# A change to a kernel

A Trainium2 kernel in Tile. Each change is traced through the code before it is run; then its result is given, and at the end why.

## The inputs

From the reference program:

~~~python
D_MODEL = 1024
BATCH = 1
SEQ = 2048
DEPTH = 1
CONV_WIDTH = D_MODEL // 2
CONV_K = 3
RWKV_WIDTH = D_MODEL - CONV_WIDTH
HEAD_SIZE = 64
RWKV_HEADS = RWKV_WIDTH // HEAD_SIZE
D_DECAY_LORA = 64
D_AAA_LORA = 64
D_GATE_LORA = 128
D_FF = -(-8 * D_MODEL // (3 * 256)) * 256
N_MOD = 6
DEEPNORM_ALPHA = (2.0 * DEPTH) ** 0.25
DEEPNORM_BETA = (8.0 * DEPTH) ** -0.25
LN_EPS = 1e-5
GN_EPS = 64e-5
N_CONV_COLS = 3 * CONV_WIDTH
N_SHIFT_COLS = 3 * RWKV_WIDTH + D_DECAY_LORA + D_AAA_LORA + D_GATE_LORA
N_IN_COLS = N_CONV_COLS + N_SHIFT_COLS
kernel_name = "hymba_conv_rwkv7_deepnorm_adaln"
_drawn_inputs = setup_inputs
def setup_inputs(seed: int = 0) -> dict:
    key = jax.random.key(seed)
    ks = jax.random.split(key, 24)
    def nrm(k, shape, scale):
        return jax.random.normal(k, shape, jnp.float32) * scale
    L, D = DEPTH, D_MODEL
    return {
        "x": nrm(ks[0], (BATCH, SEQ, D), 1.0),
        "c": nrm(ks[1], (BATCH, D), 1.0),
        "w_mod": nrm(ks[2], (L, D, N_MOD * D), 0.1 * D ** -0.5),
        "b_mod": nrm(ks[3], (L, N_MOD * D), 0.02),
        "w_in": nrm(ks[4], (L, D, N_IN_COLS), D ** -0.5),
        "conv_w": nrm(ks[5], (L, CONV_K, CONV_WIDTH), CONV_K ** -0.5),
        "mu_shift": jax.random.uniform(ks[6], (L, N_SHIFT_COLS), jnp.float32),
        "w0": jax.random.uniform(ks[7], (L, RWKV_WIDTH), jnp.float32, -5.0, -1.0),
        "w_decay_up": nrm(ks[8], (L, D_DECAY_LORA, RWKV_WIDTH), 0.1 * D_DECAY_LORA ** -0.5),
        "a0": nrm(ks[9], (L, RWKV_WIDTH), 0.1),
        "a_up": nrm(ks[10], (L, D_AAA_LORA, RWKV_WIDTH), 0.1 * D_AAA_LORA ** -0.5),
        "g_up": nrm(ks[11], (L, D_GATE_LORA, RWKV_WIDTH), D_GATE_LORA ** -0.5),
        "k_k": 0.85 + nrm(ks[12], (L, RWKV_WIDTH), 0.02),
        "k_a": 1.0 + nrm(ks[13], (L, RWKV_WIDTH), 0.02),
        "r_k": nrm(ks[14], (L, RWKV_HEADS, HEAD_SIZE), 0.1),
        "lnx_g": 1.0 + nrm(ks[15], (L, RWKV_WIDTH), 0.02),
        "lnx_b": nrm(ks[16], (L, RWKV_WIDTH), 0.02),
        "w_out": nrm(ks[17], (L, D, D), DEEPNORM_BETA * D ** -0.5),
        "ln1_g": 1.0 + nrm(ks[18], (L, D), 0.02),
        "ln1_b": nrm(ks[19], (L, D), 0.02),
        "w_ffn_in": nrm(ks[20], (L, D, 2 * D_FF), D ** -0.5),
        "w_ffn_out": nrm(ks[21], (L, D_FF, D), DEEPNORM_BETA * D_FF ** -0.5),
        "ln2_g": 1.0 + nrm(ks[22], (L, D), 0.02),
        "ln2_b": nrm(ks[23], (L, D), 0.02),
    }
def setup_inputs(seed=0):
    import zlib
    import numpy as np
    out = dict(_drawn_inputs(seed))
    spreads = {}
    factors = {'w_decay_up': 8.0,
     'a0': 7.069,
     'a_up': 7.212,
     'k_k': 32.986,
     'k_a': 8.0,
     'lnx_g': 23.344,
     'lnx_b': 24.348,
     'ln1_g': 2.793,
     'ln1_b': 2.72,
     'ln2_g': 7.95,
     'ln2_b': 8.219}
    for name, (base, spread) in spreads.items():
        noise = np.random.default_rng([zlib.crc32(name.encode()), seed]).standard_normal(out[name].shape)
        drawn = base * np.exp(spread * noise) if base else spread * noise
        out[name] = __import__('jax').numpy.asarray(drawn.astype(out[name].dtype))
    for name, factor in factors.items():
        out[name] = (out[name] * factor).astype(out[name].dtype)
    return out
~~~

## The kernel

This version passes the check below. Parts that the changes do not touch are left out, as marked.

~~~python
import collections
import functools
import itertools
import math
from contextlib import ExitStack, contextmanager
import concourse.bass as bass
import concourse.tile as tile
from concourse import mybir
from concourse._compat import with_exitstack
F32 = mybir.dt.float32
F32R = mybir.dt.float32r
AF = mybir.ActivationFunctionType
ALU = mybir.AluOpType
AX = mybir.AxisListType
PSUM = bass.MemoryType.PSUM
DRAM = bass.MemoryType.DRAM
P = 128
D = 1024
KT = D // P
S = 2048
DFF = 2816
FT = DFF // P
FK = FT // 2
FFS = [k + h * FK for k in range(FK) for h in range(2)]
NQ = 4
QT = S // NQ
C = 64
NC_Q = QT // C
NHP = 4
HB = 16
HT = 1024
MMB, RBB = 3, 2
ORDER = (
    ("u0", "u1", "c0", "c1", "u2", "u3", "c2", "c3"),
    ("u0", "u1", "c0", "c1", "u2", "u3", "c2", "c3", "f0", "o0"),
    ("u0", "u1", "c0", "c1", "u2", "u3", "c2", "c3"),
    ("u0", "u1", "c0", "u2", "u3", "c1", "c2", "c3", "o1", "o2"),
)
PE_K = (8, 2, 2, 2, 2, 2, 2, 2)
WARM = 13
AT = 8
AHEAD = 3
LAST = 4
D_M = 2.3
D_M0 = 0.0
D_N, D_H = 9.0, 2.7
D_SS, D_B, D_SC, D_EV, D_W, D_CH, D_PT, D_G = 2.09, 7.34, 4.73, 1.5, 2.2, 1.3, 12.0, 3.34
D_ST, D_NS, D_TR, D_GH = 1.1, 13.0, 2.0, 15.0
D_RB = 3.0
MM = 0.216
ALPHA = 2.0 ** 0.25
LN_EPS = 1e-5
GN_EPS = 64e-5
KAPPA = 0.5 * math.exp(-0.5)
V_W0, V_A0, V_KK, V_KA, V_RK, V_LG, V_LB = 0, 4, 8, 12, 16, 20, 24
V_MU = 28
V_CW = 42
V_LN1G, V_LN1B = 54, 62
V_BMOD = 70
NV = 118
K_ID, K_BLK, K_STRICT, K_INCL, K_ID64, K_RST = 0, 128, 256, 320, 384, 512
NK = 1024
HEADS = slice(0, 64), slice(64, 128)
class Interleave:
    def __init__(self):
        self.now, self.tasks, self.banks = 0.0, [], [0.0] * RBB
    def free(self, n=1):
        return lambda: sorted(self.banks)[n - 1] <= self.now
    def take(self, n=1, lag=None):
        self.banks = sorted(sorted(self.banks)[n:] + [self.now + (D_RB if lag is None else lag)] * n)
    def spawn(self, task, lasting=False):
        self.tasks.append([self.now, None, task, lasting])
    def side(self):
        for t in self.tasks:
            if t[0] <= self.now and (t[1] is None or t[1]()):
                try:
                    cost, wait, *cond = next(t[2])
                except StopIteration:
                    self.tasks.remove(t)
                    return True
                self.now += cost
                t[0], t[1] = self.now + wait, cond[0] if cond else None
                return True
        return False
    def __call__(self, stream, last=True):
        more = True
        while more or any(last or not t[3] for t in self.tasks):
            if self.side():
                continue
            cost = next(stream, 0) if more else None
            if cost == 0:
                more = False
            elif cost is not None:
                self.now += cost
            elif self.tasks and not self.side():
                self.now = min(t for t in [t[0] for t in self.tasks] + self.banks if t > self.now)
@with_exitstack
def kernel_body(
    ctx: ExitStack,
    tc: tile.TileContext,
    xT: bass.AP,
    x: bass.AP,
    cT: bass.AP,
    wmod1: bass.AP,
    wmod2: bass.AP,
    vec: bass.AP,
    win: bass.AP,
    wup: bass.AP,
    gup: bass.AP,
    wout: bass.AP,
    wfi: bass.AP,
    wfo: bass.AP,
    rows: bass.AP,
    cst: bass.AP,
    ginit: bass.AP,
    out: bass.AP,
    dbg=None,
):
    nc = tc.nc
    act, dve, pool, pe = nc.scalar, nc.vector, nc.gpsimd, nc.tensor
    load = nc.sync.dma_start
    const = ctx.enter_context(tc.tile_pool(name="const", bufs=1))
    dram = ctx.enter_context(tc.tile_pool(name="dram", bufs=1, space=DRAM))
    psum = ctx.enter_context(tc.tile_pool(name="psum", bufs=1, space=PSUM))
    yT = dram.tile([KT, P, S], F32, name="yT")
    h2d = dram.tile([KT, P, S], F32, name="h2d")
    xhd = dram.tile([S, D], F32, name="xhd")
    gtd = dram.tile([D], F32, name="gtd")
    fd = dram.tile([S // HT, 7, FK, P, 512], F32, name="fd")
    vecs = const.tile([P, NV], F32, name="vecs")
    load(out=vecs, in_=vec)
    cs = const.tile([P, KT], F32, name="cs")
    load(out=cs, in_=cT)
    kst = const.tile([P, NK], F32, name="kst")
    ident = kst[:, K_ID:K_ID + P]
    blk = kst[:, K_BLK:K_BLK + P]
    strict, incl, id64 = (kst[:, k:k + C].unsqueeze(1).to_broadcast([P, NC_Q, C])
                          for k in (K_STRICT, K_INCL, K_ID64))
    rst = kst[:, K_RST:K_RST + QT]
    ones = const.tile([P, P], F32, name="ones")
    dve.memset(ones, 1.0)
    nhalf = const.tile([P, 16], F32, name="nhalf")
    dve.memset(nhalf, -0.5)
    pmod = const.tile([P, 40], F32, name="pmod")
    sh1, sc1p, gt1p, sh2, sc2 = (pmod[:, 8 * i:8 * i + 8] for i in range(5))
    s_c = const.tile([P, KT], F32, name="s_c")
    th_c = const.tile([P, KT], F32, name="th_c")
    act.activation(th_c, cs, AF.Tanh, scale=0.5)
    dve.scalar_tensor_tensor(out=s_c, in0=th_c, scalar=1.0, in1=cs, op0=ALU.add, op1=ALU.mult)
    dve.tensor_scalar(s_c, s_c, 0.5, None, ALU.mult)
    @contextmanager
    def behind(*engines):
        with ExitStack() as stack:
            for eng in engines:
                stack.enter_context(tc.issue_after(next(
                    i for i in reversed(nc.cur_bb.bb.instructions) if i.engine == eng.engine)))
            yield
    def mm_tile(name):
        return psum.tile([P, 512], F32, tag="mm", name=name, bufs=MMB)
    def mod_sums(macc):
        def fetch(j, kt, n):
            w = lnp.tile([P, 512], F32, tag="xr", name=f"wm{j}_{kt}_{n}", bufs=2)
            load(out=w, in_=wmod2[j, kt, :, n * 512:(n + 1) * 512])
            return w
        yield 0, D_M0
        pieces = [(j, kt, n) for j in range(4) for kt in range(KT) for n in range(2)]
        w = fetch(*pieces[0])
        for (j, kt, n), then in zip(pieces, pieces[1:] + [None]):
            acc, sk, w0 = macc[:, j, n * 512:(n + 1) * 512], s_c[:, kt:kt + 1], w
            w = then and fetch(*then)
            if kt == 0:
                act.activation(acc, w0, AF.Identity, scale=sk)
            else:
                act.activation(w0, w0, AF.Identity, scale=sk)
                pool.tensor_tensor(out=acc, in0=w0, in1=acc, op=ALU.add)
            yield 0, D_M
    def mod_cols(j, acc):
        ps = mm_tile(f"psm{j}")
        for n in range(KT):
            pe.matmul(ps[:, n:n + 1], acc[:, n * P:(n + 1) * P], ones[:, 0:1], start=True, stop=True)
        dve.tensor_tensor(out=pmod[:, j * 8:j * 8 + 8], in0=ps[:, :KT],
                          in1=vecs[:, V_BMOD + j * 8:V_BMOD + j * 8 + 8], op=ALU.add)
    def mod_row(acc, bpool):
        for n in range(2):
            ns = slice(n * 512, (n + 1) * 512)
            ps = mm_tile(f"psm5_{n}")
            pe.matmul(ps, ones, acc[:, ns], start=True, stop=True)
            br = bpool.tile([1, 512], F32, tag="cg", name=f"br{n}", bufs=1)
            load(out=br, in_=rows[4, ns].unsqueeze(0))
            dve.scalar_tensor_tensor(out=br, in0=ps[0:1, :], scalar=1.0, in1=br, op0=ALU.add, op1=ALU.add)
            load(out=gtd[ns].unsqueeze(0), in_=br)
    def split(hi, lo, raw, lo_eng=None):
        act.copy(out=hi, in_=raw)
        (lo_eng or pool).tensor_sub(lo, raw, hi)
    def mm3(ps, lh, ll, rh, rl, start, stop):
        pe.matmul(ps, lh, rh, start=start, stop=False)
        pe.matmul(ps, lh, rl, start=False, stop=False)
        pe.matmul(ps, ll, rh, start=False, stop=stop)
    wp = ctx.enter_context(tc.tile_pool(name="wp", bufs=1))
    hp_ = ctx.enter_context(tc.tile_pool(name="hp", bufs=1))
    lnp = ctx.enter_context(tc.tile_pool(name="lnp", bufs=1))
    done = set()
    s2 = const.tile([P, 8], F32, name="s2")
    b2 = const.tile([P, 8], F32, name="b2")
    def f512(tag, name, bufs, dt=F32):
        return wp.tile([P, 512], dt, tag=tag, name=name, bufs=bufs)
    def half_weight(src, name):
        raw = f512("raw", "r" + name, 3)
        load(out=raw, in_=src)
        wh = f512("wh", "h" + name, 4, F32R)
        wl = f512("wl", "l" + name, 4, F32R)
        split(wh, wl, raw)
        return wh, wl
    def dense(mov, *tiles):
        pss = [mm_tile("d" + name) for _, name in tiles]
        for h in range(2):
            ws = [half_weight(w[:, 4 * h:4 * h + 4, :].rearrange("p k c -> p (k c)"), f"{name}_{h}")
                  for w, name in tiles]
            for k in range(4):
                kk, ks = 4 * h + k, slice(k * P, (k + 1) * P)
                for ps, (wh, wl) in zip(pss, ws):
                    for i, (l, r) in enumerate(((wh, mov[kk][0]), (wh, mov[kk][1]), (wl, mov[kk][0]))):
                        pe.matmul(ps, l[:, ks], r, start=kk == 0 and i == 0, stop=kk == KT - 1 and i == 2)
                        yield MM
        return pss
    def hpair(name):
        return [hp_.tile([P, QT], F32R, tag="hT", name=name + x, bufs=HB) for x in "hl"]
    def temp(name):
        return hp_.tile([P, 512], F32, tag="hT", name=name, bufs=HB)
    def norm_stats(z, u):
        st = lnp.tile([P, 2, 6], F32, tag="st", name="st" + u, bufs=5)
        for n in range(2):
            dve.bn_stats(out=st[:, n, :], in_=z[:, n * 512:(n + 1) * 512])
        return norm_scale(st, u)
    def norm_scale(st, u):
        mv = lnp.tile([P, 2], F32, tag="mv", name="mv" + u, bufs=2)
        dve.bn_aggr(out=mv, in_=st)
        rs = lnp.tile([P, 2], F32, tag="rs", name="rs" + u, bufs=2)
        pool.tensor_scalar(rs[:, 0:1], mv[:, 1:2], LN_EPS, None, ALU.add)
        pool.tensor_tensor(out=rs[:, 0:1], in0=rs[:, 0:1], in1=nhalf[:, 0:1], op=ALU.pow)
        dve.scalar_tensor_tensor(out=rs[:, 1:2], in0=mv[:, 0:1], scalar=-1.0, in1=rs[:, 0:1],
                                 op0=ALU.mult, op1=ALU.mult)
        return rs
    def fetch_y(q):
        buf = lnp.tile([P, 4, D], F32, tag="xz", name=f"yz{q}", bufs=1)
        raws = [buf[:, k // 2, k % 2 * 512:(k % 2 + 1) * 512] for k in range(KT)]
        for k, raw in enumerate(raws):
            load(out=raw, in_=yT[k, :, q * QT:(q + 1) * QT])
        return raws
    def out_proj(q, spawn, raws=None):
        qs = slice(q * QT, (q + 1) * QT)
        ys = []
        for k in range(KT):
            if raws:
                raw = raws[k]
            else:
                raw = lnp.tile([P, QT], F32, tag="xr", name=f"yr{q}_{k}", bufs=2)
# ... lines 258 to 261 left out
        def add(n, mt):
            yield 0, 2.0, run.free()
            run.take()
            pst = psum.tile([P, 4, P], F32, tag="rb", bufs=RBB, name=f"mtt{q}_{n}")
            for a in range(4):
                pe.transpose(pst[:, a, :], mt[:, a * P:(a + 1) * P], ident)
            xs = xz[:, :, n * P:(n + 1) * P]
            dve.scalar_tensor_tensor(out=xs, in0=xs, scalar=ALPHA, in1=pst, op0=ALU.mult, op1=ALU.add)
            yield 0.45, 0
        def norm():
# ... lines 272 to 279 left out
            hb = lnp.tile([P, KT, P], F32, tag="hb", name=f"hb{q}", bufs=1)
            for a in range(4):
                z = xz[:, a, :]
                t0 = q * QT + a * P
                for n in range(2):
                    yield 0, 0, run.free()
                    run.take(1, D_H + 1)
                    ps = psum.tile([P, 4, P], F32, tag="rb", bufs=RBB, name=f"ht{q}_{a}_{n}")
# ... lines 288 to 298 left out
        for ns in ((0, 1), (2,), (3,), (4,), (5,), (6, 7)):
            pss = yield from dense(ys, *((wout[n], f"o{q}_{n}") for n in ns))
            if ns[0] == 0:
                while q and ("norm", q - 1) not in done:
                    yield None
                xz = lnp.tile([P, 4, D], F32, tag="xz", name=f"xz{q}", bufs=1)
                load(out=xz, in_=x[qs, :].rearrange("(a p) d -> p a d", p=P))
            for n, ps in zip(ns, pss):
                mt = lnp.tile([P, QT], F32, tag="mt", name=f"mt{q}_{n}", bufs=1)
                act.activation(mt, ps, AF.Identity, scale=gt1p[:, n:n + 1])
                spawn(add(n, mt))
        spawn(norm(), True)
    with ExitStack() as ph1:
        rw = ph1.enter_context(tc.tile_pool(name="rw", bufs=1))
        dsc = ph1.enter_context(tc.tile_pool(name="dsc", bufs=1, space=DRAM))
        omu = rw.tile([P, 14], F32, name="omu")
        dve.tensor_scalar(omu, vecs[:, V_MU:V_MU + 14], -1.0, 1.0, ALU.mult, ALU.add)
        mu = vecs[:, V_MU:V_MU + 14]
        hvec = rw.tile([P, 40], F32, name="hvec")
# ... lines 318 to 328 left out
        uph = rw.tile([P, 512], F32R, name="uph")
        upl = rw.tile([P, 512], F32R, name="upl")
        gu = rw.tile([P, 512], F32, name="gu")
        blkr = rw.tile([P, P], F32R, name="blkr")
        carry = rw.tile([P, 2, 14], F32, name="carry")
        dve.memset(carry, 0.0)
        zcar = rw.tile([P, 4, 2], F32, name="zcar")
        dve.memset(zcar, 0.0)
        Sst = [rw.tile([P, C], F32, name=f"Sst{i}") for i in range(NHP)]
        for i in range(NHP):
            pool.memset(Sst[i], 0.0)
        Gfs = [rw.tile([P, NC_Q, C], F32, name=f"Gf{i}") for i in range(2)]
        Gds = [dsc.tile([8, NC_Q, 16, 16], F32, name=f"Gd{i}") for i in range(2)]
        H16s = [rw.tile([P, NC_Q, C], F32, name=f"H16{i}") for i in range(1)]
        for t in H16s:
            pool.memset(t, 0.0)
        def late_loads():
            load(out=kst, in_=cst)
            raw = f512("raw", "upraw", 3)
            load(out=raw, in_=wup)
            split(uph, upl, raw)
            load(out=gu, in_=gup)
            act.copy(out=blkr, in_=blk)
        def t2k(tag, name, bufs=1, dt=F32):
            return rw.tile([P, QT], dt, tag=tag, name=name, bufs=bufs)
        def shifted(q, ps, i, o):
            a = t2k("A", "A", 1)
            act.activation(a, ps, AF.Identity, scale=omu[:, i:i + 1])
            m = mu[:, i:i + 1]
            dve.scalar_tensor_tensor(out=o[:, 1:QT], in0=ps[:, 0:QT - 1], scalar=m, in1=a[:, 1:QT],
                                     op0=ALU.mult, op1=ALU.add)
            dve.scalar_tensor_tensor(out=o[:, 0:1], in0=carry[:, q % 2, i:i + 1], scalar=m, in1=a[:, 0:1],
                                     op0=ALU.mult, op1=ALU.add)
            act.copy(out=carry[:, 1 - q % 2, i:i + 1], in_=ps[:, QT - 1:QT])
        def c3(ap):
            return ap.rearrange("p (c t) -> p c t", t=C)
        def unit(n, q, hp, r, kx, vx, lo):
# ... lines 366 to 368 left out
            def until(what, i):
                return lambda: i < 0 or (what, i) in done
            def each(f):
                for c in range(NC_Q):
                    for h in range(2):
                        f(c, h, heads[h], heads[1 - h])
            def rb(name, shape=(NC_Q, C)):
                return psum.tile([P, *shape], F32, tag="rb", bufs=RBB, name=name + u)
            cols = slice(hp * P, (hp + 1) * P)
            psz = mm_tile("z" + u)
            psa = psum.tile([P, 512], F32, tag="rb", bufs=RBB, name="a" + u)
# ... lines 380 to 401 left out
            pss = psum.tile([P, NC_Q], F32, tag="rb", bufs=RBB, name="ss" + u)
            each(lambda c, h, hr, kr: pe.matmul(pss[hr, c:c + 1], sq[hr, c * C:(c + 1) * C], ones[hr, 0:1],
                                                start=True, stop=True))
            rn2 = rw.tile([P, NC_Q], F32, tag="rn2", name="rn2" + u, bufs=3)
# ... lines 406 to 410 left out
            BK = rw.tile([P, NC_Q, 2 * C], F32, tag="BK", name="BK" + u, bufs=1)
            dve.tensor_tensor(out=BK[:, :, 0:C], in0=c3(kP), in1=c3(x1), op=ALU.mult)
            pool.tensor_tensor(out=BK[:, :, C:2 * C], in0=c3(kP), in1=c3(x2), op=ALU.mult)
            rk = t2k("sq", "rk" + u)
            pool.tensor_tensor(out=rk, in0=kx, in1=mk, op=ALU.mult)
# ... lines 416 to 422 left out
            Pc = rw.tile([P, NC_Q, C + 1], F32, tag="Pc", name="Pc" + u, bufs=2)
            pool.memset(Pc[:, :, 0:1], 1.0)
            act.activation(Pc[:, :, 1:C + 1], c3(cum), AF.Exp, scale=-KAPPA)
            Ak = rw.tile([P, NC_Q, C], F32, tag="Ak", name="Ak" + u, bufs=1)
            dve.scalar_tensor_tensor(out=Ak, in0=c3(kx), scalar=nkk[:, hp:hp + 1], in1=Pc[:, :, 0:C],
                                     op0=ALU.mult, op1=ALU.mult)
            R = rw.tile([P, NC_Q, C], F32, tag="R", name="R" + u, bufs=2)
            pool.tensor_tensor(out=R, in0=c3(r), in1=Pc[:, :, 1:C + 1], op=ALU.mult)
            VU = rw.tile([P, NC_Q, 2, C], F32, tag="VU", name="VU" + u, bufs=2)
            ps = rb("v")
# ... lines 433 to 447 left out
            Np = rw.tile([P, NC_Q, C], F32, tag="Np", name="Np" + u, bufs=2)
# ... lines 449 to 452 left out
            AV = rw.tile([P, NC_Q, 2, C], F32, tag="AV", name="AV" + u, bufs=2)
# ... lines 454 to 461 left out
            AK = rw.tile([P, NC_Q, C], F32, tag="AK", name="AK" + u, bufs=1)
            dve.tensor_tensor(out=AK, in0=ps2, in1=strict, op=ALU.mult)
            yield 1.15, D_ST
            BT = []
            for c4 in range(2):
                yield 0, 0, run.free()
                run.take()
                t = rw.tile([P, 4, 2 * C], F32, tag="BT", name=f"BT{u}_{c4}", bufs=4)
# ... lines 470 to 480 left out
            for h in range(2):
                t = rw.tile([P, NC_Q, C], F32, tag="Ym", name=f"Ym{u}_{h}", bufs=4)
# ... lines 483 to 493 left out
            Nd = dsc.tile([8, NC_Q, 16, 16], F32, tag="Nd", name="Nd" + u, bufs=2)
# ... lines 495 to 497 left out
            Ns = rw.tile([P, 256], F32, tag="Ns", name="Ns" + u, bufs=1)
            load(out=Ns, in_=Nd.rearrange("b c s t -> (b c) (s t)").unsqueeze(0).to_broadcast([2, 64, 256]))
            Nv = Ns.rearrange("p (s t) -> p s t", t=16)
            G = rw.tile([P, 8, 16], F32, tag="G", name="G" + u, bufs=1)
            load(out=G.rearrange("p j t -> p (j t)"), in_=ginit)
            pr = rw.tile([P, 512], F32, tag="pr", name="pr" + u, bufs=2)
# ... lines 504 to 519 left out
            LT = rw.tile([P, NC_Q, C], F32, tag="pr", name="LT" + u, bufs=2)
# ... lines 521 to 524 left out
            psz = psum.tile([P, NC_Q, C], F32, tag="sv", name="pz" + u, bufs=1)
# ... lines 526 to 528 left out
            Z = rw.tile([P, NC_Q, C], F32, tag="pr", name="Z" + u, bufs=2)
            act.copy(out=Z, in_=psz)
            yield 1.15, 1.6
            psd = psum.tile([P, NC_Q, C], F32, tag="sv", name="pd" + u, bufs=1)
# ... lines 533 to 538 left out
            GT = rw.tile([P, NC_Q, 32], F32, tag="G", name="GT" + u, bufs=1)
            dve.transpose(out=GT, in_=Gf[:, :, 0:32])
            yield 1.15, 3.0
            Q = rw.tile([P, NC_Q, 32], F32, tag="pr", name="Q" + u, bufs=2)
            psq = psum.tile([P, NC_Q, 32], F32, tag="sv", name="pq" + u, bufs=1)
# ... lines 544 to 552 left out
            psg = psum.tile([P, NC_Q, 32], F32, tag="sv", name="pg" + u, bufs=1)
# ... lines 554 to 564 left out
            WT = rw.tile([P, NC_Q, C], F32, tag="WT", name="WT" + u, bufs=1)
# ... lines 566 to 584 left out
            MT = rw.tile([P, NC_Q, C], F32, tag="MT", name="MT" + u, bufs=1)
# ... lines 586 to 592 left out
            S = rw.tile([P, NC_Q, C], F32, tag="S", name="S" + u, bufs=1)
            act.copy(out=S[:, 0, :], in_=Sst[hp])
            psS = psum.tile([P, NC_Q, C], F32, tag="ch", name="s" + u, bufs=1)
# ... lines 596 to 598 left out
            psY = psum.tile([P, NC_Q, C], F32, tag="y", name="y" + u, bufs=1)
# ... lines 600 to 613 left out
            ms = rw.tile([P, NC_Q], F32, tag="ms", name="ms" + u, bufs=2)
            dve.tensor_reduce(out=ms, in_=y8, axis=AX.X, op=ALU.add)
            pool.tensor_scalar(ms, ms, -1.0 / C, None, ALU.mult)
            yc = rw.tile([P, NC_Q, C], F32, tag="yc", name="yc" + u, bufs=1)
            dve.tensor_tensor(out=yc, in0=y8, in1=ms.unsqueeze(2).to_broadcast([P, NC_Q, C]), op=ALU.add)
            ysq = rw.tile([P, NC_Q, C], F32, tag="yo", name="ysq" + u, bufs=1)
            act.activation(ysq, yc, AF.Square)
            vs = rw.tile([P, NC_Q], F32, tag="vs", name="vs" + u, bufs=2)
# ... lines 622 to 626 left out
            psT = psum.tile([P, NC_Q, C], F32, tag="y", name="pt" + u, bufs=1)
# ... lines 628 to 633 left out
            psG = psum.tile([P, 512], F32, tag="y", name="g" + u, bufs=1)
# ... lines 635 to 640 left out
        def conv(q, g, hT, got):
            psc = got.pop(0) if got else (yield from dense(hT, (win[4 + g], f"{q}_{4 + g}")))[0]
            cg = t2k("cg", f"cg{q}_{g}")
            act.copy(out=cg, in_=psc)
            psu = got.pop(0) if got else (yield from dense(hT, (win[8 + g], f"{q}_{8 + g}")))[0]
            z = rw.tile([P, QT + 2], F32, tag="z", name=f"z{q}_{g}", bufs=1)
            pool.tensor_copy(z[:, 0:2], zcar[:, g, :])
# ... lines 648 to 653 left out
            dve.scalar_tensor_tensor(out=t, in0=z[:, 2:QT + 2], scalar=w[2], in1=t, op0=ALU.mult, op1=ALU.add)
            psb, = yield from dense(hT, (win[g], f"{q}_{g}"))
            dve.tensor_tensor(out=t, in0=t, in1=psb, op=ALU.mult)
            load(out=yT[g, :, q * QT:(q + 1) * QT], in_=t)
        class Inputs:
            def __init__(self, q):
                self.q, self.got = q, []
            def __getitem__(self, k):
                while len(self.got) <= k:
                    self.make(len(self.got))
                return self.got[k]
            def make(self, k):
                q = self.q
                xr = lnp.tile([P, QT], F32, tag="xr", name=f"xr{q}_{k}", bufs=2)
                load(out=xr, in_=xT[k, :, q * QT:(q + 1) * QT])
                hh, hl = hpair(f"h{q}_{k}")
                act.activation(hh, xr, AF.Identity, scale=sc1p[:, k:k + 1], bias=sh1[:, k:k + 1])
                dve.tensor_scalar(xr, xr, sc1p[:, k:k + 1], sh1[:, k:k + 1], ALU.mult, ALU.add)
                dve.tensor_sub(hl, xr, hh)
                self.got.append((hh, hl))
        def start(hT):
            tiles = (24, 25, 12, 16, 20)
            pss = [psum.tile([P, 512], F32, tag=tag, name=f"d0_{i}", bufs=bufs)
                   for i, (tag, bufs) in zip(tiles, (("mm", MMB),) * 3 + (("rb", RBB),) * 2)]
            macc = lnp.tile([P, 4, D], F32, tag="xz", name="macc0", bufs=1)
            w_slots = [macc[:, 1 + i, :] for i in range(3)]
            w_slots += [rw.tile([P, KT * P], F32, tag="AV", name=f"wm0_ax{i}", bufs=2) for i in range(2)]
            yms = [[rw.tile([P, 512], F32, tag="Ym", name=f"wm0_ym{i}{j}", bufs=4) for j in range(2)] for i in range(2)]
            w_slots += [rw.tile([P, KT * P], F32, tag="BK", name="wm0_BK", bufs=1)]
            yms += [[rw.tile([P, 512], F32, tag=tag, name=f"wm0_{tag}", bufs=1) for tag in ("WT", "MT")]]
            w_slots = [(w[:, 0:512], w[:, 512:1024]) for w in w_slots] + yms
            w_slots = [[temp(f"wm0_{i}_{j}") for j in range(2)] for i in range(4)] + w_slots + w_slots[:3]
            r_slots = [lnp.tile([P, D], F32, tag="hb", name="r0_hb", bufs=1)]
            r_slots += [rw.tile([P, D], F32, tag="VU", name=f"r0_VU{i}", bufs=2) for i in range(2)]
# ... lines 688 to 691 left out
            b1p = rw.tile([P, KT], F32, tag="rn2", name="b1p", bufs=3)
            dve.tensor_scalar(b1p, vecs[:, V_BMOD + KT:V_BMOD + 2 * KT], 1.0, None, ALU.add)
            mods, xs, raws, ws, accs = [], [], {}, {}, {}
            def fetch(n):
                mods.append(w_slots[2 * n:2 * n + 2])
                for j, w in enumerate(mods[n]):
                    for i in range(2):
                        load(out=w[i], in_=wmod1[1 - j, n, :, i * 512:(i + 1) * 512])
                xr = t2k(("tz", "Pi", "ta", "nb", "sq", "yo", "yc", "cg")[n], f"xr0_{n}")
                load(out=xr, in_=xT[n, :, 0:QT])
                xs.append(xr)
            def fetch_w(i, h):
                raws[i, h] = next(r_slots)
                load(out=raws[i, h], in_=win[i][:, 4 * h:4 * h + 4, :].rearrange("p k c -> p (k c)"))
            def weight(i, h):
                if i >= 24:
                    ws[i, h] = [f512("w" + x, f"{x}0_{i}_{h}", 4, F32R) for x in "hl"]
                else:
                    ws[i, h] = [rw.tile([P, 512], F32R, tag=tag, name=f"{x}0_{i}_{h}", bufs=bufs)
                                for x, (tag, bufs) in zip("hl", itertools.islice(p_slots, 2))]
                split(*ws[i, h], raws[i, h])
            def sums(n):
                for j, kn in ((1, KT), (0, KT - PE_K[n])):
                    if kn:
                        acc = accs[n, j] = (macc[:, 0, n * P:(n + 1) * P] if j else
                                            rw.tile([P, P], F32, tag="G", name=f"acc{n}", bufs=1))
                        for kt in range(kn):
                            wk, sk = mods[n][1 - j][kt // 4][:, kt % 4 * P:(kt % 4 + 1) * P], s_c[:, kt:kt + 1]
                            if kt == 0:
                                dve.tensor_scalar(acc, wk, sk, None, ALU.mult)
                            else:
                                dve.scalar_tensor_tensor(out=acc, in0=wk, scalar=sk, in1=acc, op0=ALU.mult, op1=ALU.add)
            def operand(n):
                ps = psum.tile([P, 512], F32, tag=("sv", "ch", "y")[n % 3], name=f"psm0_{n}", bufs=1)
# ... lines 726 to 729 left out
                for kt in range(KT - pk, KT):
                    pe.matmul(ps[:, 0:1], mods[n][1][kt // 4][:, kt % 4 * P:(kt % 4 + 1) * P], s_c[:, kt:kt + 1], start=kt == KT - pk,
                              stop=kt == KT - 1 and pk == KT)
                for j in range(2):
                    if (n, j) in accs:
# ... lines 735 to 758 left out
            for k in range(KT):
# ... lines 760 to 769 left out
                for at, (n, m) in enumerate(passes):
                    if at == AT and k + 1 < KT:
                        operand(k + 1)
                        for i in late:
                            weight(i, 1)
                    w, r = ws[tiles[n], h][m // 2], hT[k][m % 2]
                    pe.matmul(pss[n], w[:, ks], r, start=k == 0 and m == 0, stop=k == KT - 1 and m == 1)
                    yield MM
            late_loads()
            return pss
        def low_rank(q, ps, ps2):
            t1 = t2k("r", f"lr{q}")
            shifted(q, ps, 12, t1)
            act.activation(t1[0:64], t1[0:64], AF.Tanh)
            th = t2k("th", f"th{q}", 1, F32R)
            tl = t2k("tl", f"tl{q}", 1, F32R)
            split(th, tl, t1, dve)
            sg = t2k("sg", f"sg{q}", 2)
            shifted(q, ps2, 13, sg)
            act.activation(sg, sg, AF.Tanh, scale=0.5)
            dve.tensor_scalar(sg, sg, 0.5, 0.5, ALU.mult, ALU.add)
            return th, tl, sg
        def rkv(q, hp, hT, lo, got):
            n = NHP * q + hp
            u = f"{q}_{hp}"
            ps = got.pop(0) if got else (yield from dense(hT, (win[12 + hp], f"{q}_{12 + hp}")))[0]
            r = t2k("r", "r" + u)
            shifted(q, ps, hp, r)
            ps = got.pop(0) if got else (yield from dense(hT, (win[16 + hp], f"{q}_{16 + hp}")))[0]
            kx = t2k("k", "k" + u)
            shifted(q, ps, 4 + hp, kx)
            ps = got.pop(0) if got else (yield from dense(hT, (win[20 + hp], f"{q}_{20 + hp}")))[0]
            vx = t2k("v", "v" + u)
            shifted(q, ps, 8 + hp, vx)
            spawn(unit(n, q, hp, r, kx, vx, lo))
        def finish_mod(macc):
            for j in (2, 3, 4):
                mod_cols(j, macc[:, j - 2, :])
            mod_row(macc[:, 3, :], rw)
            dve.tensor_scalar(gt1p, gt1p, 1.0, None, ALU.add)
            dve.scalar_tensor_tensor(out=s2, in0=sc2, scalar=1.0, in1=vecs[:, V_LN1G:V_LN1G + 8],
                                     op0=ALU.add, op1=ALU.mult)
            dve.scalar_tensor_tensor(out=b2, in0=sc2, scalar=1.0, in1=vecs[:, V_LN1B:V_LN1B + 8],
                                     op0=ALU.add, op1=ALU.mult)
            dve.tensor_tensor(out=b2, in0=b2, in1=sh2, op=ALU.add)
            yield 2.5
        def stream():
            for q in range(NQ):
                hT = Inputs(q) if q else []
                got = yield from (dense(hT, (win[24], f"{q}_24"), (win[25], f"{q}_25")) if q else start(hT))
                lo = low_rank(q, got.pop(0), got.pop(0))
                if q == 0:
                    macc = lnp.tile([P, 4, D], F32, tag="xz", name="macc1", bufs=1)
                    sums = mod_sums(macc)
                    spawn(sums)
                todo = list(ORDER[q])
                while todo:
                    at = 0
                    while todo[at][0] == "u" and not ready(NHP * q + int(todo[at][1])):
                        at = next((j for j, x in enumerate(todo) if x[0] in "co" and "f0" not in todo[:j]), None)
                        if at is None:
                            yield None
                            at = 0
                    kind, i = todo.pop(at)
                    i = int(i)
                    if kind == "u":
                        yield from rkv(q, i, hT, lo, got)
                    elif kind == "c":
                        yield from conv(q, i, hT, got)
                    elif kind == "f":
                        for _ in sums:
                            pass
                        yield from finish_mod(macc)
                    else:
                        yield from out_proj(i, spawn)
        def ready(n):
            return n == 0 or ("prep", n - 1) in done
        with tc.manual_schedule(engines={mybir.EngineType.PE}):
            run = Interleave()
            spawn = run.spawn
            run(stream(), False)
    PRODS = (
        (3, ("11",), ("12", "-22")),
        (5, ("11", "12"), ("22",)),
        (1, ("11", "22"), ("11", "22")),
        (4, ("22",), ("21", "-11")),
        (7, ("12", "-22"), ("21", "22")),
        (2, ("21", "22"), ("11",)),
        (6, ("21", "-11"), ("11", "12")),
    )
    def plus_minus(out, blocks, terms, eng=None):
        a, b = terms
        (eng or dve).tensor_tensor(out=out, in0=blocks[a], in1=blocks[b.lstrip("-")],
                                   op=ALU.subtract if b[0] == "-" else ALU.add)
    def combine(blocks, terms, hi, lo, out, lo_eng):
        if len(terms) == 1:
            t = blocks[terms[0]]
        else:
            t = out()
            plus_minus(t, blocks, terms)
        split(hi, lo, t, lo_eng)
        return hi, lo
    def gather(c, i, ps, t, u):
        def add(b, in0, in1, op=ALU.add):
            if (b, t) not in c:
                c[b, t] = temp(f"c{b}{u}")
            dve.tensor_tensor(out=c[b, t], in0=in0, in1=in1, op=op)
        if i in (3, 4):
            b = "22" if i == 3 else "21"
            c[b, t] = temp(f"c{b}{u}")
            act.copy(out=c[b, t], in_=ps)
        if i == 5:
            add("12", ps, c["22", t])
        elif i == 1:
            add("22", ps, c["22", t])
            add("11", c["22", t], c["12", t], ALU.subtract)
        elif i in (4, 7):
            add("11", ps, c["11", t])
        elif i == 2:
            add("21", ps, c["21", t])
            add("22", c["22", t], ps, ALU.subtract)
        elif i == 6:
            add("22", ps, c["22", t])
    banks = itertools.cycle((("mm", MMB), ("rb", RBB), ("ch", 1), ("mm", MMB), ("rb", RBB), ("sv", 1),
                             ("mm", MMB), ("y", 1)))
    def bank(name):
        tag, bufs = next(banks)
        return psum.tile([P, 512], F32, tag=tag, name=name, bufs=bufs)
    with ExitStack() as ph2:
        fa = ph2.enter_context(tc.tile_pool(name="fa", bufs=1, reuse_waits="tile"))
        U = {}
        def cycle(*makers):
            it = itertools.cycle(makers)
            return lambda: next(it)()
        def moving(half):
            def operand(i, k, terms, raws, n):
                hi, lo = [fa.tile([P, 512], F32R, tag=f"h2{i}", name=f"u{x}{half}_{i}_{k}", bufs=8) for x in "hl"]
                U[half, i, k] = combine(raws, terms, hi, lo, sums, (dve, pool)[n % 2])
            def fetch(t, name, k):
                kk, n = 4 * (int(name[0]) - 1) + k, int(name[1]) - 1
                t0 = half * HT + n * 512
                load(out=t, in_=h2d[kk, :, t0:t0 + 512])
                return t
            def own():
                return fa.tile([P, 512], F32, tag="us", name=f"us{half}", bufs=1)
            names = ("12", "22", "11", "21")
            hb = lnp.tile([P, 2, 512], F32, tag="hb", name=f"bh{half}", bufs=1)
            if half == 0:
                sums = cycle(lambda: hb[:, 0, :], lambda: hb[:, 1, :], own)
                for k in range(4):
                    raws = {}
                    for b in names:
                        t = (lnp.tile([P, 512], F32, tag="xr", name=f"b{k}_{b}", bufs=2) if b == "21" else
                             fa.tile([P, 512], F32, tag="rawx", name=f"b{k}_{b}", bufs=4))
                        raws[b] = fetch(t, b, k)
                    for n, (i, _, terms) in enumerate(PRODS):
                        operand(i, k, terms, raws, n + k)
                return
            xz = lnp.tile([P, 4, D], F32, tag="xz", name="bz", bufs=1)
            slots = [xz[:, i // 2, i % 2 * 512:(i % 2 + 1) * 512] for i in range(8)] + [hb[:, 0, :], hb[:, 1, :]]
            slots += [lnp.tile([P, 512], F32, tag="xr", name=f"bx{i}", bufs=2) for i in range(2)]
            slots += [temp(f"bt{i}") for i in range(4)]
            sums = cycle(lambda: temp("us"), own)
            raws = {k: {} for k in range(4)}
            for b in names:
                for k in range(4):
                    raws[k][b] = fetch(slots.pop(0), b, k)
            yield
            for i, _, terms in PRODS:
                for k in range(4):
                    operand(i, k, terms, raws[k], k)
                yield
        def weights():
            for half in range(S // HT):
                for ff in FFS:
                    u = f"{half}_{ff}"
                    raws = {}
                    for b in ("11", "12", "22", "21"):
                        raws[b] = (f512("raw", f"w{u}_{b}", 3) if b[0] == "1" else
                                   fa.tile([P, 512], F32, tag="rawx", name=f"w{u}_{b}", bufs=4))
                        h = int(b[1]) - 1
                        load(out=raws[b],
                             in_=wfi[(int(b[0]) - 1) * FT + ff][:, 4 * h:4 * h + 4, :].rearrange("p k c -> p (k c)"))
                    for i, terms, _ in PRODS:
                        yield combine(raws, terms, f512("wh", f"wh{u}_{i}", 4, F32R), f512("wl", f"wl{u}_{i}", 4, F32R),
                                      lambda: temp(f"ws{u}_{i}"), pool)
        def ffn_in():
            for _ in moving(0):
                pass
            todo = weights()
            got = list(itertools.islice(todo, AHEAD))
            for half in range(S // HT):
                F = {}
                for n_ff, ff in enumerate(FFS):
                    between = half == 0 and n_ff == 1
                    u = f"{half}_{ff}"
                    M, c = {}, {}
                    after = moving(half + 1) if ff == FFS[-1] and half + 1 < S // HT else iter(())
                    next(after, None)
                    if between:
                        while ("norm", NQ - 2) not in done:
                            yield None
                        raws = fetch_y(NQ - 1)
                    for n, (i, _, _) in enumerate(PRODS):
                        if not between or n < 7 - AHEAD:
                            got += itertools.islice(todo, 1)
                        wh, wl = got.pop(0)
                        M[i] = bank(f"f{u}_{i}")
                        for k in range(4):
                            ks = slice(k * P, (k + 1) * P)
                            mm3(M[i], wh[:, ks], wl[:, ks], *U[half, i, k], k == 0, k == 3)
                            yield 3 * MM
                        next(after, None)
                        gather(c, i, M[i], 0, u)
                    if half and ff == FFS[2]:
                        late_rows()
                    if half and ff == FFS[-1]:
                        got3.extend(itertools.islice(todo3, AHEAD))
                    for n in range(HT // 512):
                        g, up = c[f"1{n + 1}", 0], c[f"2{n + 1}", 0]
                        th = temp(f"th{u}_{n}")
                        act.activation(th, g, AF.Tanh, scale=0.5)
                        dve.scalar_tensor_tensor(out=th, in0=th, scalar=1.0, in1=g, op0=ALU.add, op1=ALU.mult)
                        dve.scalar_tensor_tensor(out=th, in0=th, scalar=0.5, in1=up, op0=ALU.mult, op1=ALU.mult)
                        F[f"{n + 1}{1 + ff // FK}"] = th
                    if ff >= FK:
                        k = ff - FK
                        for i, terms, _ in PRODS:
                            if len(terms) == 1:
                                t = F[terms[0]]
                            else:
                                t = temp(f"fs{half}_{i}_{k}")
                                plus_minus(t, F, terms)
                            load(out=fd[half, i - 1, k], in_=t)
                    if between:
                        yield from out_proj(NQ - 1, run.spawn, raws)
                        got += itertools.islice(todo, AHEAD)
        rw3 = []
        def late_rows():
            rws = lnp.tile([P, 4, D], F32, tag="xz", name="rws", bufs=1)
            b2r = lnp.tile([P, D], F32, tag="hb", name="b2r", bufs=1)
            rw3.extend([rws[:, i, :] for i in range(4)] + [b2r])
            load(out=rws[:, 0, :], in_=gtd.partition_broadcast(P))
            for i in range(4):
                load(out=rw3[1 + i], in_=rows[i].partition_broadcast(P))
            pool.tensor_scalar(rws[:, 1:3, :], rws[:, 1:3, :], ALPHA, None, ALU.mult)
        def residual(c, half, b, t):
            t0, ms = half * HT + (int(b[0]) - 1) * 512 + t * P, slice((int(b[1]) - 1) * 512, int(b[1]) * 512)
            r = lnp.tile([P, 512], F32, tag="xr", name=f"r{half}_{b}_{t}", bufs=2)
            load(out=r, in_=xhd[t0:t0 + P, ms])
            (pool if half else dve).tensor_tensor(out=r, in0=r, in1=rw3[1][:, ms], op=ALU.mult)
            pool.tensor_tensor(out=r, in0=r, in1=rw3[2][:, ms], op=ALU.add)
            dve.tensor_tensor(out=c[b, t], in0=c[b, t], in1=r, op=ALU.add)
        stats = {}
        def stat(c, half, b, t):
            if (half, b[0], t) not in stats:
                stats[half, b[0], t] = lnp.tile([P, 2, 6], F32, tag="st", name=f"st{half}_{b}_{t}", bufs=5)
            dve.bn_stats(out=stats[half, b[0], t][:, int(b[1]) - 1, :], in_=c[b, t])
        def norm(c, half, a, t):
            t0 = half * HT + (int(a) - 1) * 512 + t * P
            rs = norm_scale(stats[half, a, t], f"b{half}_{a}_{t}")
            for m in range(2):
                ms = slice(m * 512, (m + 1) * 512)
                z = c.pop((f"{a}{m + 1}", t))
                act.activation(z, z, AF.Identity, scale=rs[:, 0:1], bias=rs[:, 1:2])
                dve.tensor_tensor(out=z, in0=z, in1=rw3[3][:, ms], op=ALU.mult)
                end = m and half == S // HT - 1
                (dve if end else pool).tensor_tensor(out=z, in0=z, in1=rw3[4][:, ms], op=ALU.add)
                load(out=out[0, t0:t0 + P, ms], in_=z)
        W = {}
        def weight(b, k):
            if (b, k) not in W:
                ms = slice((int(b[1]) - 1) * 512, int(b[1]) * 512)
                tag = "h2" + "514726"[len(W) // 8]
                w = W[b, k] = fa.tile([P, 512], F32, tag=tag, name=f"w{b}_{k}", bufs=8)
                load(out=w, in_=wfo[FK * (int(b[0]) - 1) + k, :, ms])
                (pool if b in ("12", "21") else dve).tensor_tensor(out=w, in0=w, in1=rw3[0][:, ms], op=ALU.mult)
            return W[b, k]
        steps = [(half, p, k) for half in range(S // HT) for p in range(7) for k in range(FK)]
        def f_loads():
            for half, p, k in steps:
                i = PRODS[p][0]
                f = fa.tile([P, 512], F32, tag="rawx", name=f"fr{half}_{i}_{k}", bufs=4)
                load(out=f, in_=fd[half, i - 1, k])
                yield f
        def w_loads():
            for _, p, k in steps:
                names = [b.lstrip("-") for b in PRODS[p][2]]
                yield {b: weight(b, k) for b in names}
        def operands():
            fs, ws, blocks = f_loads(), w_loads(), []
            got = list(itertools.islice(fs, 2))
            for half, p, k in steps:
                got += itertools.islice(fs, 1)
                f = got.pop(0)
                i, _, terms = PRODS[p]
                u = f"{half}_{i}_{k}"
                fh = fa.tile([P, 512], F32R, tag="h23", name="fh" + u, bufs=8)
                fl = fa.tile([P, 512], F32R, tag="h23", name="fl" + u, bufs=8)
                split(fh, fl, f, dve)
                t = None
                if len(terms) == 2:
                    t = (lnp.tile([P, 512], F32, tag="mt", name="ws" + u, bufs=1) if k % 2 else
                         fa.tile([P, 512], F32, tag="us", name="ws" + u, bufs=1))
                blocks += itertools.islice(ws, 4 - len(blocks))
                yield fh, fl, *combine(blocks.pop(0), terms, f512("wh", "oh" + u, 4, F32R),
                                       f512("wl", "ol" + u, 4, F32R), lambda: t, pool)
        with tc.manual_schedule(engines={mybir.EngineType.PE}):
            todo3, got3 = operands(), []
            run(ffn_in())
        c, M, later = ({}, {}), {}, collections.deque()
        def after(half, i):
            then = {
                1: ((residual, "11"), (residual, "12")),
                4: ((residual, "21"),),
                7: ((stat, "11"), (stat, "12"), (norm, "1")),
                2: ((stat, "21"), (residual, "22")),
                6: ((stat, "22"), (norm, "2")),
            }.get(i, ())
            return [[functools.partial(f, c[half], half, a, t) for f, a in then] for t in range(4)]
        for n, (half, p, k) in enumerate(steps):
            got3 += itertools.islice(todo3, 1)
            i = PRODS[p][0]
            if k == 0:
                M[i] = [psum.tile([P, 512], F32, tag=tag, name=f"o{half}_{i}_{t}", bufs=bufs) for t, (tag, bufs) in
                        enumerate(((("mm", MMB),) * 3 + (("ch", 1),), (("rb", RBB),) * 2 + (("sv", 1), ("y", 1)))[p % 2])]
            if later and n % 2:
                for f in later.popleft():
                    f()
            if n >= len(steps) - LAST:
                continue
            fh, fl, wh, wl = got3.pop(0)
            for t in range(4):
                ts = slice(t * P, (t + 1) * P)
                mm3(M[i][t], fh[:, ts], fl[:, ts], wh, wl, k == 0, k == FK - 1)
            if k < FK - 1:
                continue
            for t in range(4):
                gather(c[half], i, M[i][t], t, f"{half}_{t}")
            fs = after(half, i)
            if fs[0]:
                later.extend(fs)
        while later:
            for f in later.popleft():
                f()
        with tc.manual_schedule(engines={mybir.EngineType.PE}):
            for t, fs in enumerate(after(half, i)):
                ts = slice(t * P, (t + 1) * P)
                for m, (fh, fl, wh, wl) in enumerate(got3):
                    mm3(M[i][t], fh[:, ts], fl[:, ts], wh, wl, False, m == len(got3) - 1)
# ... lines 1120 to 1124 left out
    def c(a):
        return np.ascontiguousarray(a)
# ... lines 1127 to 1167 left out
_OUTS = [((1, S, D), "float32")]
def kernel(**inputs):
    import numpy as _np
    import concourse.bacc as _bacc
    import concourse.tile as _tile
    from concourse import mybir as _mybir
    from concourse.bass_utils import run_bass_kernel_spmd as _run
    nc = _bacc.Bacc("TRN2", target_bir_lowering=False, num_devices=1)
    arrays, args = {}, []
    for name, a in _arrays(inputs).items():
        arrays[f"in_{name}_dram"] = a
        args.append(nc.dram_tensor(f"in_{name}_dram", a.shape, _mybir.dt.from_np(a.dtype), kind="ExternalInput").ap())
    for i, (shape, dtype) in enumerate(_OUTS):
        dt = _mybir.dt.from_np(_np.dtype(dtype))
        args.append(nc.dram_tensor(f"out_{i}_dram", shape, dt, kind="ExternalOutput").ap())
# ... lines 1183 to 1188 left out
~~~

## The check

Each version is built for the chip and then run in the instruction-level simulator with its race detector on. The run must end, and the outputs must be finite and agree with the reference within bounds. A version can fail by a data race, a semaphore race, a deadlock, NaN or inf, wrong values, a read of memory that it has not written, or a refusal by the build. The simulator fills memory that was never written with NaN and refuses most reads of bytes that still belong to an earlier tile. Tile gives a tile its slot at its first write; tiles of one tag take their slots in the order in which the code first writes them, while other ready work may be reordered; a deadlock over slots is found when the kernel is built.

## Change 1, to the kernel above

~~~diff
--- before.py
+++ after.py
@@ -34,7 +34,7 @@
     ("u0", "u1", "c0", "c1", "u2", "u3", "c2", "c3"),
     ("u0", "u1", "c0", "c1", "u2", "u3", "c2", "c3", "f0", "o0"),
     ("u0", "u1", "c0", "c1", "u2", "u3", "c2", "c3"),
-    ("u0", "u1", "c0", "u2", "u3", "c1", "c2", "c3", "o1", "o2"),
+    ("u0", "u1", "c0", "u2", "u3", "c1", "c2", "c3", "o1"),
 )
 PE_K = (8, 2, 2, 2, 2, 2, 2, 2)
 WARM = 13
@@ -954,6 +954,7 @@
                         yield combine(raws, terms, f512("wh", f"wh{u}_{i}", 4, F32R), f512("wl", f"wl{u}_{i}", 4, F32R),
                                       lambda: temp(f"ws{u}_{i}"), pool)
         def ffn_in():
+            yield from out_proj(NQ - 2, run.spawn)
             for _ in moving(0):
                 pass
             todo = weights()
@@ -961,7 +962,7 @@
             for half in range(S // HT):
                 F = {}
                 for n_ff, ff in enumerate(FFS):
-                    between = half == 0 and n_ff == 1
+                    between = half == 0 and n_ff == 2
                     u = f"{half}_{ff}"
                     M, c = {}, {}
                     after = moving(half + 1) if ff == FFS[-1] and half + 1 < S // HT else iter(())
~~~

### Trace

1. The diff, hunk by hunk.
 - Hunk 1: `"o2"` leaves `ORDER[3]`, so stream() no longer runs out_proj(2).
 - Hunk 2: `yield from out_proj(NQ - 2, run.spawn)` opens ffn_in. It touches tags `xr`, `xz`, `mt`, `hb`, `st`, `mv`, `rs` (lnp), `raw`/`wh`/`wl` (wp), `hT` (hp), PSUM `mm` and `rb`, and DRAM `yT`, `h2d`, `xhd`.
 - Hunk 3: `between` becomes true at n_ff = 2 rather than 1. It moves fetch_y(3) and out_proj(3), over the same tags except `xr`, behind one more pass of the ff loop.

2. Hunk 1: does anything in phase 1 depend on o2? At q = 3, o1 is now last, and `spawn(norm(), True)` makes norm(1) lasting. `run(stream(), False)` may therefore return with norm(1) unfinished; the same `run` object carries it into `run(ffn_in())`. Units are spawned without `lasting`, so they all finish in the first run, and every write of `yT` for q = 2 is emitted before out_proj(2) reads it. Nothing is lost here.

3. Hunk 2: are the pools alive, and is `h2d` ready? lnp, wp, hp_, dram and psum belong to the outer context; only rw and dsc close with ph1. In out_proj(2) the line `while q and ("norm", q - 1) not in done: yield None` holds back xz2 until norm(1) is finished. So moving(0), which reads tokens 0 to 1023, comes after norm(0) and norm(1) in the code. gt1p was set by f0 at q = 1. The order is sound.

4. Hunk 2: can the single `hb` slot lock? moving(0) takes `bh0`, and norm(2) takes `hb2`. Between `spawn(norm(), True)` and `for _ in moving(0)` there is no yield, so norm(2) has not started; moving(0) at half 0 also emits all its work without a yield. `bh0` comes first and needs no PE work for its release: its sums are read by split on act and dve or pool, and the `h2{i}` tags have 8 slots for 4 × 2 tiles. This one closes.

5. Hunk 2: weight tags. out_proj(2) ends before `todo = weights()`, so no prefetched `wh`/`wl` sits in the 4 slots. For hunk 3, at n_ff = 2, `got` starts with 3 entries, n = 0..3 pulls the other 4, and n = 4..6 pulls none; `got` is empty when out_proj(3) starts. That count does not depend on which n_ff is chosen.

6. Hunk 3: what is live in `hT` (HB = 16) when out_proj(3) starts? FFS is 0, 11, 1, 12, 2, ... with FK = 11.
 - n_ff = 0, ff = 0: `th = temp(...)` twice, kept as F["11"] and F["21"].
 - n_ff = 1, ff = 11: F["12"] and F["22"]; `if ff >= FK` then reads all four and stores to `fd`. No later reader remains. The old `between` sat here.
 - n_ff = 2, ff = 1: two new `th` tiles, F["11"] and F["21"]. `ff >= FK` is false, so nothing reads them out. Then `yield from out_proj(NQ - 1, run.spawn, raws)` begins with both live.

7. How many `hT` slots does out_proj(3) need? The lines filling `ys` are left out. The printed use `dense(ys, ...)` indexes `mov[kk][0]` and `mov[kk][1]` for kk = 0..7, for six groups of output tiles, so `ys` is eight hi/lo pairs held to the last group. hpair is the printed maker of such a [P, QT] F32R pair, on tag `hT`, and the same pattern appears in Inputs.make. That makes 16 tiles against 16 slots.

8. Following slots: fourteen of the sixteen can be placed, covering pairs 0 to 6. Pair 7 needs the slots of the two `th` tiles. Their last readers are plus_minus and `load(out=fd[half, i - 1, k], in_=t)` at n_ff = 3, which for mixed terms also need F["12"] or F["22"] of ff = 12, made from M[i] of that pass. Those matmuls stand behind out_proj(3) on PE, which `manual_schedule` keeps in code order. The first out_proj(3) group needs pair 7 at kk = 7. So PE waits for pair 7, pair 7 waits for the `th` slots, and those wait for later PE work. Reordering on other engines cannot break this cycle.

9. Remaining place: moving(1) starts at n_ff = 21, well after norm(3); its `xz` order after `xz3` is unchanged in kind.

10. Weighing: hunks 1 and 2 hold up. Hunk 3 gives a slot cycle on `hT` on every schedule, provided `ys` uses hpair. The forecast is a deadlock found while building.

Verdict before the run: it deadlocks (chance of passing: 5 in 100).

### Result

The version deadlocked.

~~~text
DeadlockException: Deadlock detected!
Tile xz3_15858 (needed by I-15859, InstDMACopy from kernel.py::305) is waiting for a slot of tag 'xz' of pool 'lnp' (bufs=1); all of that tag's slots are held by yz3_15608.
Tile r0_11_0_24318 (needed by I-24319, InstDMACopy from kernel.py::1020) is waiting for a slot of tag 'xr' of pool 'lnp' (bufs=2); all of that tag's slots are held by bx0_19312, bx1_19313.
Tile w0_13_22_16539 (needed by I-16540, InstDMACopy from kernel.py::951) is waiting for a slot of tag 'rawx' of pool 'fa' (bufs=4); all of that tag's slots are held by w0_12_21_16140, w0_12_22_16138, w0_2_21_16304, w0_2_22_16302.
Tile y3_7h_15780 (needed by I-15782, InstTensorCopy from kernel.py::193) is waiting for a slot of tag 'hT' of pool 'hp' (bufs=16); all of that tag's slots are held by th0_1_0_15744, th0_1_1_15748, y3_0h_15752, y3_0l_15753, y3_1h_15756, y3_1l_15757, y3_2h_15760, y3_2l_15761, y3_3h_15764, y3_3l_15765, y3_4h_15768, y3_4l_15769, y3_5h_15772, y3_5l_15773, y3_6h_15776, y3_6l_15777.
Tile ho3_3_0_15918 (needed by I-15920, InstTensorCopy from kernel.py::193) is waiting for a slot of tag 'wh' of pool 'wp' (bufs=4); all of that tag's slots are held by ho3_0_1_15824, ho3_1_1_15830, ho3_2_0_15867, ho3_2_1_15897.
Tile ro3_4_1_15985 (needed by I-15986, InstDMACopy from kernel.py::209) is waiting for a slot of tag 'raw' of pool 'wp' (bufs=3); all of that tag's slots are held by ro3_3_0_15916, ro3_3_1_15940, ro3_4_0_15961.
If the tiles on a line above must be live at the same time, raise bufs= for their tag or give some of them another tag.
  line 1184, in kernel: with _tile.TileContext(nc, schedule_with_timeline_sim=True) as tc:
~~~

## Trying a fix

Step 8 found it. Of the 16 `hT` holders, th0_1_0 and th0_1_1 are F["11"] and F["21"] of ff = 1; the other fourteen are pairs 0 to 6, so y3_7h waits. Calling out_proj(3) after an odd n_ff leaves no F tile awaiting a reader; 3 keeps the delay.

~~~diff
--- before.py
+++ after.py
@@ -963,5 +963,5 @@
                 F = {}
                 for n_ff, ff in enumerate(FFS):
-                    between = half == 0 and n_ff == 2
+                    between = half == 0 and n_ff == 3
                     u = f"{half}_{ff}"
                     M, c = {}, {}
~~~

At n_ff = 3, ff = 12, all readers of the four F tiles are emitted before out_proj(3), so all 16 `hT` slots can be freed without later PE work. The prefetch still drains at n = 6, and n_ff = 21, where moving(1) starts, leaves norm(3) many passes. The message shows yz3 holding `xz`, so xz2 had been released. What remains open is a value fault or race from out_proj(2)'s move, hidden by the failed build; that seems small. Chance of passing: 88 in 100.

The patched version passed the check.

The run confirms that out_proj(3) after the pass n_ff = 3 removes the slot cycle, and it found no race or wrong value behind it; no later odd n_ff was run, and the patched version was not run on a chip. The patch cures the fault and keeps both moves: out_proj(2) in `ffn_in`, and out_proj(3) later than at first. It gives up only the chosen pass, n_ff = 2. Hunks 1 and 2 were not tested apart.

## Why change 1 failed

The deciding rule is a count from `HB = 16`: eight hi/lo pairs take every `hT` slot, so out_proj(3) can complete only where no other live `hT` tile needs later PE work for its release. Before the change, `n_ff == 1` gave that protection: with ff = 11, `if ff >= FK` holds, so the last readers of all four F tiles stand ahead of out_proj(3).

On a chip. The build stops while the instructions are being ordered, so no program exists and nothing reaches a chip.

The trace in hindsight. The forecast was right. Steps 6 to 8 decided it. Step 7 rested on left-out lines, since those filling `ys` are not printed; the message's tile names on tag `hT` settle that doubt. The cycle through later PE work in step 8 fits the waits listed, though the message does not spell out PE order. Steps 2 to 4, on moving out_proj(2) into `ffn_in`, are supported by the patched version, which leaves that move in place and passes.

To carry over. When a block that holds many tiles of one tag at once is moved, add its tiles to those of that tag still awaiting a reader at the new point. Where the sum exceeds the slots, check whether that reader, or any work that it needs, stands behind the block on an engine kept in code order. Here the readers are on other engines, and it is the matmuls they need that stand behind the block on PE.
